# A change to a kernel

A Trainium2 kernel in raw Bass. Each change is traced through the code before it is run; then its result is given, and at the end why.

## The inputs

From the reference program:

~~~python
D_MODEL = 1024
BATCH = 1
SEQ = 512
DEPTH = 2
CHUNK = 64
Q_BLOCK = 128
DSA_Q_BLOCK = 64
ROPE_THETA = 10000.0
HEAD_DIM = 64
LN_EPS = 1e-5
DIFF_HEADS = 4
DIFF_V_DIM = 2 * HEAD_DIM
DSA_HEADS = 8
IDX_HEADS = 4
DSA_TOPK_MAX = 256
IDX_W_SCALE = (IDX_HEADS * HEAD_DIM) ** -0.5
FOX_HEADS = 8
N_BRANCH = 3
BRANCH_WIDTH = 512
N_EXPERTS = 32
N_GROUPS = 4
EXPERTS_PER_GROUP = N_EXPERTS // N_GROUPS
TOP_K = 2
D_EXPERT = 512
MOE_BLOCK = 128
DEEPNORM_ALPHA = (2 * DEPTH) ** 0.25
DEEPNORM_BETA = (8 * DEPTH) ** -0.25
DIFF_QK_WIDTH = DIFF_HEADS * 2 * HEAD_DIM
DIFF_V_WIDTH = DIFF_HEADS * DIFF_V_DIM
DSA_WIDTH = DSA_HEADS * HEAD_DIM
IDX_Q_WIDTH = IDX_HEADS * HEAD_DIM
FOX_WIDTH = FOX_HEADS * HEAD_DIM
IN_SPLITS = (DIFF_QK_WIDTH, DIFF_QK_WIDTH, DIFF_V_WIDTH,
             DSA_WIDTH, DSA_WIDTH, DSA_WIDTH,
             IDX_Q_WIDTH, HEAD_DIM, IDX_HEADS,
             FOX_WIDTH, FOX_WIDTH, FOX_WIDTH, FOX_HEADS,
             N_BRANCH * D_MODEL)
def setup_inputs(seed: int = 0) -> dict:
    key = jax.random.key(seed)
    ks = jax.random.split(key, 20)
    def nrm(k, shape, scale):
        return jax.random.normal(k, shape, jnp.float32) * scale
    x = nrm(ks[0], (BATCH, SEQ, D_MODEL), 1.0)
    offset = jax.random.randint(ks[1], (BATCH, 1), 0, SEQ, dtype=jnp.int32)
    positions = offset + jnp.arange(SEQ, dtype=jnp.int32)[None, :]
    return {
        'x': x,
        'positions': positions,
        'ln_in_g': 1.0 + nrm(ks[2], (D_MODEL,), 0.02),
        'ln_in_b': nrm(ks[3], (D_MODEL,), 0.02),
        'w_in': nrm(ks[4], (DEPTH, D_MODEL, IN_WIDTH), D_MODEL ** -0.5),
        'b_forget': 3.0 + nrm(ks[5], (DEPTH, FOX_HEADS), 0.5),
        'diff_lam': nrm(ks[6], (DEPTH, 4, HEAD_DIM), 0.1),
        'diff_norm_g': 1.0 + nrm(ks[7], (DEPTH, DIFF_V_DIM), 0.02),
        'w_br': nrm(ks[8], (DEPTH, N_BRANCH, BRANCH_WIDTH, D_MODEL),
                    BRANCH_WIDTH ** -0.5 * DEEPNORM_BETA),
        'w_o': nrm(ks[9], (DEPTH, D_MODEL, D_MODEL), D_MODEL ** -0.5 * DEEPNORM_BETA),
        'ln1_g': 1.0 + nrm(ks[10], (DEPTH, D_MODEL), 0.02),
        'ln1_b': nrm(ks[11], (DEPTH, D_MODEL), 0.02),
        'w_router': nrm(ks[12], (D_MODEL, N_EXPERTS), D_MODEL ** -0.5),
        'b_router': nrm(ks[13], (N_EXPERTS,), 0.01),
        'w_gate': nrm(ks[14], (DEPTH, N_EXPERTS, D_MODEL, D_EXPERT), D_MODEL ** -0.5),
        'w_up': nrm(ks[15], (DEPTH, N_EXPERTS, D_MODEL, D_EXPERT), D_MODEL ** -0.5),
        'w_down': nrm(ks[16], (DEPTH, N_EXPERTS, D_EXPERT, D_MODEL),
                      D_EXPERT ** -0.5 * DEEPNORM_BETA),
        'ln2_g': 1.0 + nrm(ks[17], (DEPTH, D_MODEL), 0.02),
        'ln2_b': nrm(ks[18], (DEPTH, D_MODEL), 0.02),
    }
def setup_inputs(seed=0):
    import zlib
    import numpy as np
    out = dict(_drawn_inputs(seed))
    spreads = {}
    factors = {'diff_norm_g': 3.552}
    for name, (base, spread) in spreads.items():
        noise = np.random.default_rng([zlib.crc32(name.encode()), seed]).standard_normal(out[name].shape)
        drawn = base * np.exp(spread * noise) if base else spread * noise
        out[name] = __import__('jax').numpy.asarray(drawn.astype(out[name].dtype))
    for name, factor in factors.items():
        out[name] = (out[name] * factor).astype(out[name].dtype)
    return out
~~~

## The kernel

This version passes the check below. Parts that the changes do not touch are left out, as marked.

~~~python
import math
from contextlib import ExitStack
import numpy as np
import concourse.bass as bass
from concourse import mybir
ALU = mybir.AluOpType
ACT = mybir.ActivationFunctionType
AX = mybir.AxisListType
F32 = mybir.dt.float32
BF16 = mybir.dt.bfloat16
I32 = mybir.dt.int32
U32 = mybir.dt.uint32
P = 128
T = 512
NT = T // P
D = 1024
KD = D // P
DEPTH = 2
HD = 64
# ... lines 20 to 23 left out
NEG = -1e30
TAKEN = -3e38
TOPK = 128
NEXP = 32
NGRP = 4
EPG = NEXP // NGRP
# ... lines 30 to 35 left out
COL = dict(dq=0, dk=512, dv=1024, sq=1536, sk=2048, sv=2560, iq=3072, ik=3328, iw=3392,
           fq=3396, fk=3908, fv=4420, ff=4932, g=4940)
BRANCHES = ("f", "d", "s")
# ... lines 39 to 41 left out
CAP = 80
NOV = (2 * T - 1) // CAP
OVQ = (T - 1) // CAP
NBLK = NEXP + NOV
NPAIR = NEXP // 2
RING = 6
# ... lines 48 to 53 left out
    def __init__(self, book, name, sem, turns=NPAIR):
        self.book, self.sem, self.turns = book, sem, turns
# ... lines 56 to 58 left out
        book.live[name] = self.n
    def tick(self, key=None, by=1):
        s = self.book.scope
        self.n[s] += by
        if key is not None:
            self.marks[key] = (s, self.n[s])
        return by
# ... lines 66 to 79 left out
    def at(self, key, l=0, i=NPAIR - 1):
        s, n = self.marks.get(key, ("pre", 0))
        return self.value(s, n, l, i)
    def start(self, l=0, i=0):
        return self.value(self.book.scope if self.book.scope == "pair" else "layer", 0, l, i)
    def now(self, l=0, i=NPAIR - 1):
        return self.value(self.book.scope, self.n[self.book.scope], l, i)
class Book:
    def __init__(self):
        self.totals, self.marks, self.live, self.where, self.scope = {}, {}, {}, {}, "pre"
# ... lines 90 to 96 left out
        self.full = Signal(book, f"bank{b}", full)
        self.read = read
def trunk(nc, book, ins, out):
    (x, positions, ln_in_g, ln_in_b, w_in, b_forget, diff_lam, diff_norm_g, w_br, w_o, ln1_g, ln1_b,
     w_router, b_router, w_gate, w_up, w_down, ln2_g, ln2_b,
     c_f32, c_bf16, c_lam) = ins
    C = CAP
    x_rows = nc.dram_tensor("x_rows", [NBLK * C, D], F32).ap()
    y_rows = nc.dram_tensor("y_rows", [NBLK * C, D], F32).ap()
    with ExitStack() as ctx:
# ... lines 107 to 111 left out
        bank = [Bank(book, b, ps[:, b, :], ctx.enter_context(nc.semaphore(f"bank{b}_full")),
                     ctx.enter_context(nc.semaphore(f"bank{b}_read"))) for b in range(8)]
# ... lines 114 to 118 left out
        ident, perm, tri, ones = (cf[:, i * P:(i + 1) * P] for i in range(4))
        iota_e = cf[:, 4 * P:4 * P + NEXP]
        iota_g = cf[:, 4 * P + NEXP:4 * P + 2 * NEXP]
# ... lines 122 to 127 left out
        br = sb("br", [P, NEXP])
        w_ff = sb("w_ff", [P, KD, 8])
        b_f = sb("b_f", [8, 1])
        lamv = sb("lamv", [P, 4, HD])
        lamw = sb("lamw", [P, 8])
        laminit = sb("laminit", [P, 2])
        norm_g = sb("norm_g", [P, P])
        iw = sb("iw", [P, NT, IDX_H])
        small = sb("small", [P, 64])
        stats = sb("stats", [P, NT, 2, 6])
        moments = sb("moments", [P, NT, 2])
        rstd = sb("rstd", [P, NT])
        scr = sb("scr", [P, 18176])
# ... lines 141 to 152 left out
        ptb = scr[:, 14336:16384].rearrange("p (n w) -> p n w", n=2)
# ... lines 154 to 160 stand in the diff
        onorm = [sb("onorm0", [P, P])[:, :], sb("onorm1", [P, P])[:, :]]
        ln_g, ln_b = scr[:, 4096:5120], scr[:, 5120:6144]
# ... lines 163 to 165 left out
        xT = [scr[:, 10240 + n * KD * C:10240 + (n + 1) * KD * C].rearrange("p (k c) -> p k c", c=C) for n in range(2)]
        hid = [scr[:, 11520 + n * 384:11520 + n * 384 + FE * C].rearrange("p (k c) -> p k c", c=C) for n in range(2)]
        act_g = [scr[:, 12288 + n * 512:12288 + n * 512 + FE * C].rearrange("p (k c) -> p k c", c=C) for n in range(2)]
        RT = 14336
        aff = scr[:, RT:RT + 128].rearrange("p (t e) -> p t e", e=NEXP)
        sel = scr[:, RT + 128:RT + 256].rearrange("p (t e) -> p t e", e=NEXP)
        srt = scr[:, RT + 256:RT + 384].rearrange("p (g e) -> p g e", e=EPG)
        gsc = scr[:, RT + 384:RT + 416].rearrange("p (t g) -> p t g", g=8)
        gtop = scr[:, RT + 416:RT + 448].rearrange("p (t g) -> p t g", g=8)
        gidx = scr[:, RT + 448:RT + 480].bitcast(U32).rearrange("p (t g) -> p t g", g=8)
        gidf = scr[:, RT + 480:RT + 484]
        etop = scr[:, RT + 484:RT + 516].rearrange("p (t g) -> p t g", g=8)
        eidx = scr[:, RT + 516:RT + 548].bitcast(U32).rearrange("p (t g) -> p t g", g=8)
        eidf = scr[:, RT + 548:RT + 556].rearrange("p (k t) -> p k t", k=2)
        hot = scr[:, RT + 560:RT + 816].rearrange("p (k t e) -> p k t e", k=2, e=NEXP)
        both = scr[:, RT + 816:RT + 944].rearrange("p (t e) -> p t e", e=NEXP)
        gm = scr[:, RT + 944:RT + 1072].rearrange("p (t e) -> p t e", e=NEXP)
        tmp = scr[:, RT + 1072:RT + 1200].rearrange("p (t e) -> p t e", e=NEXP)
        cum = scr[:, RT + 1200:RT + 1232]
        ovc = scr[:, RT + 1232:RT + 1264]
        base = scr[:, RT + 1264:RT + 1296]
        k8 = [scr[:, RT + 1296 + 8 * i:RT + 1304 + 8 * i].rearrange("p (k t) -> p k t", k=2) for i in range(8)]
        wts, rank, quo, bas, slotf, r8a, r8b, wsum = k8
        slot = scr[:, RT + 1360:RT + 1368].bitcast(U32).rearrange("p (k t) -> p k t", k=2)
        ovt = scr[0:1, RT + 1368:RT + 1368 + NOV * NEXP].rearrange("p (j e) -> p j e", e=NEXP)
        schedf = scr[0:1, RT + 1368 + NOV * NEXP:RT + 1368 + NOV * NEXP + 1 + NOV]
        wts_keep = sb("wts_keep", [P, 2, NT])
# ... lines 193 to 207 left out
        x_land = signal("x_land")
        pos_land = signal("pos_land")
        zero_land = signal("zero_land")
        small_land = signal("small_land")
        ln_land = signal("ln_land")
        out_land = signal("out_land")
        land = [signal(f"land{s}", NPAIR - 1) for s in range(RING)]
        dve_seq = signal("dve_seq")
        act_seq = signal("act_seq")
        pool_seq = signal("pool_seq")
        moments_ready = signal("moments_ready")
        rstd_ready = signal("rstd_ready")
        h_ready = signal("h_ready")
# ... lines 221 to 224 left out
        lam_prod = signal("lam_prod")
# ... lines 226 to 237 left out
        xin_land = [signal(f"xin_land{n}") for n in range(2)]
# ... lines 239 to 253 left out
        pieces = ["idx"]
# ... lines 255 to 269 left out
        with nc.Block() as block:
# ... lines 271 to 279 left out
            def alone(eng):
                eng.sem_inc(idle, 1)
# ... lines 282 to 285 left out
            def overflow(eng, l, body):
# ... lines 287 to 294 left out
                book.scope = "tail"
                eng.reg_add(blocks_before[eng.engine], blocks_before[eng.engine], n_over)
# ... lines 297 to 332 stand in the diff
                            parts = [(w_in[one, :, COL["iq"]:COL["iw"]].rearrange("o (k p) c -> p (o k) c", p=P),
# ... lines 334 to 363 left out
            def _(pe):
# ... lines 365 to 367 left out
                def free(b, l=0, i=0):
                    pe.wait_ge(bank[b].read, bank[b].full.now(l, i))
                def filled(ins, b, key):
                    book.where[key] = b
# ... lines 372 to 388 stand in the diff
                    free(b, l)
# ... lines 390 to 432 left out
                    pe.wait_ge(small_land.sem, small_land.at("all", l))
# ... lines 434 to 456 left out
                        pe.wait_ge(cum_ready.sem, cum_ready.at("cum", l))
# ... lines 458 to 517 left out
                        filled(nc.tensor.transpose(bank[b].t[:, 0:P], onorm[n % 2], ident), b, ("on", n))
# ... lines 519 to 549 left out
                def output(l):
# ... lines 551 to 553 left out
                    for t in range(NT):
                        for half in range(2):
                            b = 4 + (2 * t + half) % 4
                            free(b, l)
                            for k in range(KD):
                                w = cols(in_slot["wo0" if k < KB else "wo1"], KB)
# ... lines 560 to 565 stand in the diff
                            in_sbuf(2 * (t % 2) + half, (key, t, half), l)
# ... lines 567 to 574 left out
                    pe.wait_ge(hot_ready.sem, hot_ready.at("hot", l))
# ... lines 576 to 581 left out
                def turn_rows(n, b0, fill):
                    for half in range(2):
                        for k in range(4):
                            kd = 4 * half + k
                            ins = nc.tensor.transpose(bank[b0 + half].t[:, k * C:(k + 1) * C],
                                                      xin[n][:, kd * P:(kd + 1) * P], ident[0:C, 0:C])
                        fill(ins, half)
# ... lines 589 to 595 left out
                def down(n, s, half, bnk):
                    w = cols(s, FE)
                    for f in range(FE):
# ... lines 599 to 613 stand in the diff
                            free(b, l, i)
                            up(n, s, b, lambda ins: filled(ins, b, ("gu", n, m)))
                    def down_(n):
                        s = 3 * n + 2
                        pe.wait_ge(land[s].sem, land[s].at(("first", s), l) + i * land[s].total["pair"])
                        in_sbuf(3 + 2 * n, ("gu", n, 1), l, i)
# ... lines 620 to 630 stand in the diff
                    for half in range(2):
                        for k in range(4):
                            kd = 4 * half + k
# ... lines 634 to 645 left out
                pe.wait_ge(const_land.sem, const_land.at("all"))
# ... lines 647 to 652 left out
                with pe.Fori(0, DEPTH) as l:
# ... lines 654 to 658 left out
                    for br_ in BRANCHES:
                        queries_keys_values(br_, l)
                        attention(br_, l)
# ... lines 662 to 669 stand in the diff
                    book.scope = "tail"
                    for b in range(8):
                        pe.wait_ge(bank[b].read, bank[b].full.now(l))
# ... lines 673 to 675 left out
            def _(act):
                rope_n = [0]
                def filled(b, key, l=0, i=NPAIR - 1):
                    act.wait_ge(bank[b].full.sem, bank[b].full.at(key, l, i))
                def in_sbuf(b, key, l=0, i=NPAIR - 1):
                    act.wait_ge(bank[b].read, bank[b].full.at(key, l, i))
                def copy(dst, b, src, scale=1.0):
                    nc.scalar.activation(dst, src, ACT.Copy, scale=scale).then_inc(bank[b].read, 1)
                def take_hT(key, l=0):
                    for t in range(NT):
                        for half in range(2):
                            b = 2 * (t % 2) + half
                            filled(b, (key, t, half), l)
                            copy(hT[:, 4 * half:4 * half + 4, tok(t)], b,
                                 bank[b].t.rearrange("p (k c) -> p k c", c=P))
# ... lines 691 to 751 left out
                def gates(br, l):
                    for c in range(KD):
                        b = c % 2
                        filled(b, ("g", br, c), l)
                        if c >= 2:
# ... lines 757 to 766 stand in the diff
                    rope_n[0] = 0
                    act.wait_ge(h_ready.sem, h_ready.start(l))
                    act.wait_ge(dve_seq.sem, dve_seq.at("trig"))
# ... lines 770 to 780 left out
                    act.wait_ge(lam_prod.sem, lam_prod.at("lam", l))
                    nc.scalar.activation(lamw[:, 4:6], lamw[:, 2:4], ACT.Exp).then_inc(lam_exp.sem, lam_exp.tick("lam"))
# ... lines 783 to 790 left out
                    take_hT("ln1", l)
# ... lines 792 to 802 stand in the diff
                            nc.scalar.activation(act_g[n], bank[b].t[:, 0:FE * C].rearrange("p (k c) -> p k c", c=C),
                                                 ACT.Silu).then_inc(bank[b].read, 1)
                        def y_half(n):
# ... lines 806 to 816 stand in the diff
                        act.wait_ge(over_gu.sem, over_gu.value("over", 1, 0, b))
                        nc.scalar.activation(act_g[0], bank[2].t[:, 0:FE * C].rearrange("p (k c) -> p k c", c=C),
# ... lines 819 to 822 left out
            def _(dve):
                V = nc.vector
                def link(ins, l=0, i=NPAIR - 1, key=None):
                    ins.then_inc(dve_seq.sem, dve_seq.tick(key))
                    dve.wait_ge(dve_seq.sem, dve_seq.now(l, i))
                def filled(b, key, l=0, i=NPAIR - 1):
                    dve.wait_ge(bank[b].full.sem, bank[b].full.at(key, l, i))
# ... lines 830 to 853 stand in the diff
                    V.tensor_tensor(r1, z[r % 2], cos, ALU.mult).then_inc(dve_seq.sem, dve_seq.tick())
# ... lines 855 to 862 left out
                def index_scores(l):
                    m = 0
                    for t in range(1, NT):
                        W = width(t)
                        for hd in range(IDX_H):
# ... lines 868 to 871 left out
                            else:
                                ins = V.scalar_tensor_tensor(score[t], relu[m % 2][:, 0:W], w1, score[t], ALU.mult,
# ... lines 874 to 880 left out
                    dve.wait_ge(small_land.sem, small_land.at("all", l))
# ... lines 882 to 888 left out
                        cum_ready.sem, cum_ready.tick("cum"))
# ... lines 890 to 899 left out
                    dve.wait_ge(lam_exp.sem, lam_exp.at("lam", l))
# ... lines 901 to 904 left out
                def attention(br, l):
# ... lines 906 to 941 left out
                    for n in range(NSTEP + 3):
# ... lines 943 to 948 left out
# ... lines 949 to 954 stand in the diff
                        filled(2 + b, ("br", br, c), l)
                        dst = yT[:, c, :] if br == BRANCHES[0] else prod
                        V.tensor_tensor(dst, gate[b], bank[2 + b].t, ALU.mult).then_inc(bank[2 + b].read, 1)
# ... lines 958 to 962 left out
                def mixer_rows(l):
                    def source(t):
                        for half in range(2):
                            b = 4 + (2 * t + half) % 4
                            filled(b, ("m", t, half), l)
                            hh = h[:, t, half * 512:(half + 1) * 512]
                            V.scalar_tensor_tensor(hh, hh, ALPHA, bank[b].t, ALU.mult, ALU.add).then_inc(
                                bank[b].read, 1)
                            in_sbuf(b, ("m", t, half), l)
# ... lines 972 to 1034 stand in the diff
                    L(V.tensor_tensor(r8a, r8a, eidf, ALU.add))
                    L(V.scalar_tensor_tensor(slotf, quo, -float(C), rank, ALU.mult, ALU.add))
# ... lines 1037 to 1043 stand in the diff
                    V.tensor_copy(sched[:, :], schedf).then_inc(sched_ready.sem, sched_ready.tick("sched"))
                def combine(l):
                    def source(t):
                        n = t % 2
                        dve.wait_ge(got_land[n].sem, got_land[n].at(t, l))
                        link(V.tensor_scalar(got[n][1], got[n][1], wts_keep[:, 1, t:t + 1], None, ALU.mult), l)
                        link(V.scalar_tensor_tensor(got[n][0], got[n][0], wts_keep[:, 0, t:t + 1], got[n][1],
                                                    ALU.mult, ALU.add), l)
                        V.scalar_tensor_tensor(h[:, t, :], h[:, t, :], ALPHA, got[n][0], ALU.mult, ALU.add).then_inc(
                            got_used.sem, got_used.tick(t))
                        dve.wait_ge(got_used.sem, got_used.now(l))
# ... lines 1055 to 1060 stand in the diff
                link(V.tensor_scalar(r2, z[0], 1 / (2 * math.pi), MAGIC, ALU.mult, ALU.add))
                link(V.tensor_scalar(r2, r2, MAGIC, None, ALU.subtract))
# ... lines 1063 to 1066 left out
                link(V.tensor_tensor(z[1], z[1], r2, ALU.add))
# ... lines 1068 to 1086 stand in the diff
                                    (IDX_H * HD) ** -0.5, None, ALU.mult).then_inc(bank[b_iw].read, 1)
# ... lines 1088 to 1095 stand in the diff
                    r = 3
                    for br_ in BRANCHES:
# ... lines 1098 to 1102 left out
                        attention(br_, l)
# ... lines 1104 to 1115 stand in the diff
                            filled(b, ("gu", n, 1), l, i)
                            V.tensor_tensor(hid[n], act_g[n], bank[b].t[:, 0:FE * C].rearrange(
                                "p (k c) -> p k c", c=C), ALU.mult).then_inc(bank[b].read, 1)
                        def y_half(n):
# ... lines 1120 to 1130 stand in the diff
                        dve.wait_ge(y_stored[n].sem, y_stored[n].at("y", l))
# ... lines 1132 to 1146 left out
            def _(pool):
# ... lines 1148 to 1162 left out
                def load_rows(l, n, blk, i=NPAIR - 1):
                    pool.dma_start(xin[n], x_rows[blk, :]).then_inc(xin_land[n].sem, xin_land[n].tick("x", 16))
# ... lines 1165 to 1168 left out
                pool.wait_ge(pool_seq.sem, pool_seq.now())
                alone(pool)
# ... lines 1171 to 1176 stand in the diff
                    n, rest = divmod(dst.shape[0], P)
                    pool.dma_start(dst[0:n * P, :].rearrange("(n p) d -> p n d", p=P),
                                   zero_row.unsqueeze(1).to_broadcast([P, n, D])).then_inc(
                        zero_land.sem, zero_land.tick("all", 16))
                    if rest:
                        pool.dma_start(dst[n * P:, :], zero_row[0:rest, :]).then_inc(
                            zero_land.sem, zero_land.tick("all", 16))
                count_blocks(pool)
                with pool.Fori(0, DEPTH) as l:
# ... lines 1186 to 1201 left out
                    pool.wait_ge(h_ready.sem, h_ready.at(("ln1", NT - 1), l))
                    alone(pool)
                    norm_params("ln2", ln2_g, ln2_b, l)
                    pool.wait_ge(zero_land.sem, zero_land.at("all"))
# ... lines 1206 to 1212 left out
                                in_=h[:, t, :], in_offset=None).then_inc(scattered.sem, scattered.tick("all", 16))
                    pool.wait_ge(scattered.sem, scattered.at("all", l))
                    alone(pool)
                    load_rows(l, 0, slice(0, C))
# ... lines 1217 to 1222 stand in the diff
                                pool.wait_ge(bank[b].read, bank[b].full.at(("y", n, half), l, i))
# ... lines 1224 to 1232 stand in the diff
                    book.scope = "tail"
# ... lines 1234 to 1239 stand in the diff
                        pool.wait_ge(over_ye.sem, over_ye.value("over", 1, 0, b))
# ... lines 1241 to 1283 left out
    lam = [0.8 - 0.6 * math.exp(-0.3 * l) for l in range(DEPTH)]
# ... lines 1285 to 1291 left out
    book = Book()
# ... lines 1293 to 1302 left out
~~~

## The check

Each version is built for the chip and then run in the instruction-level simulator with its race detector on. The run must end, and the outputs must be finite and agree with the reference within bounds. A version can fail by a data race, a semaphore race, a deadlock, NaN or inf, wrong values, a read of memory that it has not written, or a refusal by the build. The simulator fills memory that was never written with NaN and refuses most reads of bytes that still belong to an earlier tile.

## Change 1, to the kernel above

~~~diff
--- before.py
+++ after.py
@@ -154,7 +154,7 @@
         relu = [scr[:, 14336:14848], scr[:, 14848:15360]]
         ffx, ffe = scr[0:8, 15360:15872], scr[0:8, 15872:16384]
         score = {1: scr[:, 10240:10496], 2: scr[:, 10496:10880], 3: scr[:, 10880:11392]}
-        zero_row = scr[:, 11264:12288]
+        zero_row = scr[:, 8192:9216]
         cT = scr[0:8, 9728:10240]
         keep = scr[:, 16384:17152].bitcast(BF16)
         cos, sin = scr[:, 17152:17664], scr[:, 17664:18176]
@@ -297,36 +297,37 @@
             @block.sync
             def _(sp):
                 book.scope = "pre"
+                sp.dma_start(h[:, :, :], x[0].rearrange("(t p) d -> p t d", p=P)).then_inc(
+                    x_land.sem, x_land.tick("all", 16))
                 for src, dst in ((c_f32, cf[:, :]), (c_bf16, cb[:, :]),
                                  (w_router.rearrange("(k p) e -> p k e", p=P), wr[:, :, :]),
                                  (b_router.partition_broadcast(P), br[:, :]),
                                  (ln_in_g.partition_broadcast(P), ln_g),
                                  (ln_in_b.partition_broadcast(P), ln_b)):
                     sp.dma_start(dst, src).then_inc(const_land.sem, const_land.tick("all", 16))
-                sp.dma_start(h[:, :, :], x[0].rearrange("(t p) d -> p t d", p=P)).then_inc(
-                    x_land.sem, x_land.tick("all", 16))
                 sp.dma_start(r1.bitcast(I32), positions[0].partition_broadcast(P)).then_inc(
                     pos_land.sem, pos_land.tick("all", 16))
                 count_blocks(sp)
                 with sp.Fori(0, DEPTH) as l:
                     book.scope = "layer"
-                    sp.wait_ge(h_ready.sem, h_ready.start(l))
-                    alone(sp)
                     one = bass.ds(l, 1)
-                    for src, dst in (
-                            (w_in[one, :, COL["ff"]:COL["ff"] + 8].rearrange("o (k p) c -> p (o k) c", p=P), w_ff[:, :, :]),
-                            (b_forget[one, :].rearrange("o c -> c o"), b_f[:, :]),
-                            (diff_lam[one].rearrange("o a d -> (o a d)").partition_broadcast(P),
-                             lamv[:, :, :].rearrange("p a d -> p (a d)")),
-                            (c_lam[one, :].rearrange("o c -> (o c)").partition_broadcast(P), laminit[:, :]),
-                            (diff_norm_g[one, :].rearrange("o c -> (o c)").partition_broadcast(P), norm_g[:, :])):
-                        sp.dma_start(dst, src).then_inc(small_land.sem, small_land.tick("all", 16))
                     def multiplied(key, i=NPAIR - 1):
                         b = book.where.get(key, 0)
                         sp.wait_ge(bank[b].full.sem, bank[b].full.at(key, l, i))
                         alone(sp)
                     for n, name in enumerate(pieces):
                         s = in_slot[name]
+                        if n == RING:
+                            sp.wait_ge(h_ready.sem, h_ready.start(l))
+                            alone(sp)
+                            for src, dst in (
+                                    (w_in[one, :, COL["ff"]:COL["ff"] + 8].rearrange("o (k p) c -> p (o k) c", p=P), w_ff[:, :, :]),
+                                    (b_forget[one, :].rearrange("o c -> c o"), b_f[:, :]),
+                                    (diff_lam[one].rearrange("o a d -> (o a d)").partition_broadcast(P),
+                                     lamv[:, :, :].rearrange("p a d -> p (a d)")),
+                                    (c_lam[one, :].rearrange("o c -> (o c)").partition_broadcast(P), laminit[:, :]),
+                                    (diff_norm_g[one, :].rearrange("o c -> (o c)").partition_broadcast(P), norm_g[:, :])):
+                                sp.dma_start(dst, src).then_inc(small_land.sem, small_land.tick("all", 16))
                         if n >= RING:
                             multiplied(last_reader[pieces[n - RING]])
                         if name == "idx":
@@ -372,17 +373,19 @@
                     ins.then_inc(bank[b].full.sem, bank[b].full.tick(key))
                 def in_sbuf(b, key, l=0, i=NPAIR - 1):
                     pe.wait_ge(bank[b].read, bank[b].full.at(key, l, i))
+                def transpose_tile(key, t, l=0):
+                    pe.wait_ge(h_ready.sem, h_ready.at((key, t), l))
+                    for half in range(2):
+                        b = 2 * (t % 2) + half
+                        free(b, l)
+                        for k in range(4):
+                            kd = 4 * half + k
+                            ins = nc.tensor.transpose(bank[b].t[:, k * P:(k + 1) * P],
+                                                      h[:, t, kd * P:(kd + 1) * P], ident)
+                        filled(ins, b, (key, t, half))
                 def transpose_h(key, l=0):
                     for t in range(NT):
-                        pe.wait_ge(h_ready.sem, h_ready.at((key, t), l))
-                        for half in range(2):
-                            b = 2 * (t % 2) + half
-                            free(b, l)
-                            for k in range(4):
-                                kd = 4 * half + k
-                                ins = nc.tensor.transpose(bank[b].t[:, k * P:(k + 1) * P],
-                                                          h[:, t, kd * P:(kd + 1) * P], ident)
-                            filled(ins, b, (key, t, half))
+                        transpose_tile(key, t, l)
                 def project(key, l, weights, M=P):
                     b = turn["pj"] % 4
                     turn["pj"] += 1
@@ -560,6 +563,9 @@
                                 ins = mm(bank[b].t, yT[:, k, tok(t)], w[:, k % KB, half * 512:(half + 1) * 512],
                                          start=(k == 0), stop=(k == KD - 1))
                             filled(ins, b, ("m", t, half))
+                        if t:
+                            transpose_tile("ln1", t - 1, l)
+                    transpose_tile("ln1", NT - 1, l)
                 def transposed(key, l):
                     for t in (NT - 2, NT - 1):
                         for half in range(2):
@@ -599,15 +605,18 @@
                         ins = mm(bank[bnk].t[0:C, :], hid[n][:, f, :], w[:, f, half * 512:(half + 1) * 512],
                                  start=(f == 0), stop=(f == FE - 1))
                     return ins
+                def expert_rows(n, landed_at, l, i=0):
+                    pe.wait_ge(xin_land[n].sem, landed_at)
+                    free(0, l, i)
+                    free(1, l, i)
+                    turn_rows(n, 0, lambda ins, half: filled(ins, half, (book.scope, "x", n, half)))
                 def expert_pair(l, i):
                     def rows(n):
-                        pe.wait_ge(xin_land[n].sem, xin_land[n].start(l, i))
+                        landed_at = xin_land[n].start(l, i)
+                        expert_rows(n, landed_at if n else landed_at + 16, l, i)
+                    def gate_up(n):
                         free(0, l, i)
                         free(1, l, i)
-                        turn_rows(n, 0, lambda ins, half: filled(ins, half, ("x", n, half)))
-                    def gate_up(n):
-                        in_sbuf(0, ("x", n, 0), l, i)
-                        in_sbuf(1, ("x", n, 1), l, i)
                         for m in range(2):
                             s, b = 3 * n + m, 2 + 2 * n + m
                             pe.wait_ge(land[s].sem, land[s].at(("first", s), l) + i * land[s].total["pair"])
@@ -620,11 +629,11 @@
                         for half in range(2):
                             free(6 + half, l, i)
                             filled(down(n, s, half, 6 + half), 6 + half, ("y", n, half))
-                    rows(0)
                     gate_up(0)
                     rows(1)
                     down_(0)
                     gate_up(1)
+                    rows(0)
                     down_(1)
                 def over_block(l, j, b):
                     pe.wait_ge(over_x.sem, over_x.value("over", 16, 0, b))
@@ -662,8 +671,8 @@
                         gated_output(br_, l)
                         turn["pj"] = 0
                     output(l)
-                    transpose_h("ln1", l)
                     route(l)
+                    expert_rows(0, xin_land[0].start(l), l)
                     with pe.Fori(0, NPAIR) as i:
                         book.scope = "pair"
                         expert_pair(l, i)
@@ -757,10 +766,10 @@
                             in_sbuf(2 + b, ("br", br, c - 2), l)
                         nc.scalar.activation(gate[b], bank[b].t, ACT.Sigmoid).then_inc(bank[b].read, 1)
                 book.scope = "pre"
+                take_hT("ln0")
                 act.wait_ge(angle_ready.sem, angle_ready.at("angles"))
                 nc.scalar.activation(sin, z[0], ACT.Sin).then_inc(act_seq.sem, act_seq.tick())
                 nc.scalar.activation(cos, z[1], ACT.Sin).then_inc(act_seq.sem, act_seq.tick("trig"))
-                take_hT("ln0")
                 count_blocks(act)
                 with act.Fori(0, DEPTH) as l:
                     book.scope = "layer"
@@ -792,11 +801,12 @@
                     filled(4, "router", l)
                     nc.scalar.activation(aff, bank[4].t[:, 0:P].rearrange("p (t e) -> p t e", e=NEXP),
                                          ACT.Sigmoid).then_inc(bank[4].read, 1)
+                    def rows(n, i=0):
+                        filled(0, (book.scope, "x", n, 0), l, i)
+                        copy(xT[n][:, 0:4, :], 0, bank[0].t[:, 0:4 * C].rearrange("p (k c) -> p k c", c=C))
+                    rows(0)
                     with act.Fori(0, NPAIR) as i:
                         book.scope = "pair"
-                        def rows(n):
-                            filled(0, ("x", n, 0), l, i)
-                            copy(xT[n][:, 0:4, :], 0, bank[0].t[:, 0:4 * C].rearrange("p (k c) -> p k c", c=C))
                         def silu(n):
                             b = 2 + 2 * n
                             filled(b, ("gu", n, 0), l, i)
@@ -806,11 +816,11 @@
                             filled(6, ("y", n, 0), l, i)
                             act.wait_ge(ysb_free[n].sem, ysb_free[n].start(l, i))
                             copy(ysb[n][:, 0:512], 6, bank[6].t[0:C, :])
-                        rows(0)
                         silu(0)
-                        rows(1)
+                        rows(1, i)
                         y_half(0)
                         silu(1)
+                        rows(0, i)
                         y_half(1)
                     book.scope = "tail"
                     def over_silu(j, b):
@@ -830,24 +840,25 @@
                 def in_sbuf(b, key, l=0, i=NPAIR - 1):
                     dve.wait_ge(bank[b].read, bank[b].full.at(key, l, i))
                 def layer_norm(key, l, source):
-                    for t in range(NT):
-                        source(t)
-                        for half in range(2):
-                            ins = V.bn_stats(stats[:, t, half, :], h[:, t, half * 512:(half + 1) * 512])
-                            ins.then_inc(dve_seq.sem, dve_seq.tick())
-                        dve.wait_ge(dve_seq.sem, dve_seq.now(l))
-                        alone(dve)
-                        V.bn_aggr(moments[:, t, :], stats[:, t, :, :]).then_inc(
-                            moments_ready.sem, moments_ready.tick((key, t)))
-                    if key != "ln0":
-                        dve.wait_ge(ln_land.sem, ln_land.at(key, l))
-                    for t in range(NT):
-                        dve.wait_ge(rstd_ready.sem, rstd_ready.at((key, t), l))
-                        link(V.tensor_scalar(h[:, t, :], h[:, t, :], moments[:, t, 0:1], rstd[:, t:t + 1],
-                                             ALU.subtract, ALU.mult), l)
-                        link(V.tensor_tensor(h[:, t, :], h[:, t, :], ln_g, ALU.mult), l)
-                        V.tensor_tensor(h[:, t, :], h[:, t, :], ln_b, ALU.add).then_inc(
-                            h_ready.sem, h_ready.tick((key, t)))
+                    for t in range(NT + 1):
+                        if t < NT:
+                            source(t)
+                            for half in range(2):
+                                ins = V.bn_stats(stats[:, t, half, :], h[:, t, half * 512:(half + 1) * 512])
+                                ins.then_inc(dve_seq.sem, dve_seq.tick())
+                            dve.wait_ge(dve_seq.sem, dve_seq.now(l))
+                            alone(dve)
+                            V.bn_aggr(moments[:, t, :], stats[:, t, :, :]).then_inc(
+                                moments_ready.sem, moments_ready.tick((key, t)))
+                        if t == 1 and key != "ln0":
+                            dve.wait_ge(ln_land.sem, ln_land.at(key, l))
+                        if t:
+                            u = t - 1
+                            dve.wait_ge(rstd_ready.sem, rstd_ready.at((key, u), l))
+                            link(V.scalar_tensor_tensor(h[:, u, :], h[:, u, :], moments[:, u, 0:1], ln_g,
+                                                        ALU.subtract, ALU.mult), l)
+                            V.scalar_tensor_tensor(h[:, u, :], h[:, u, :], rstd[:, u:u + 1], ln_b,
+                                                   ALU.mult, ALU.add).then_inc(h_ready.sem, h_ready.tick((key, u)))
                 def rope(r, key, src_key, dst, l):
                     zb = book.where.get(src_key, 0)
                     in_sbuf(zb, src_key, l)
@@ -949,6 +960,8 @@
                         if br == "d" and n >= 3:
                             head_norm(n - 3)
                 def gated_sum(br, l):
+                    if br == BRANCHES[0]:
+                        dve.wait_ge(zero_land.sem, zero_land.at("all"))
                     for c in range(KD):
                         b = c % 2
                         in_sbuf(b, ("g", br, c), l)
@@ -972,63 +985,84 @@
                     return source
                 def route(l):
                     L = lambda ins: link(ins, l)
+                    def N(ins):
+                        ins.then_inc(dve_seq.sem, dve_seq.tick())
                     in_sbuf(4, "router", l)
-                    L(V.memset(gsc[:, :, :], NEG))
-                    for t in range(NT):
-                        L(V.tensor_tensor(sel[:, t, :], aff[:, t, :], br[:, :], ALU.add))
+                    N(V.memset(gsc[:, :, :], NEG))
+                    for t in range(NT):
+                        N(V.tensor_tensor(sel[:, t, :], aff[:, t, :], br[:, :], ALU.add))
+                    dve.wait_ge(dve_seq.sem, dve_seq.now(l))
+                    alone(dve)
                     for g in range(NT * NGRP):
-                        alone(dve)
-                        L(V.max(srt[:, g, :], sel.rearrange("p t e -> p (t e)")[:, g * EPG:(g + 1) * EPG]))
+                        N(V.max(srt[:, g, :], sel.rearrange("p t e -> p (t e)")[:, g * EPG:(g + 1) * EPG]))
+                    dve.wait_ge(dve_seq.sem, dve_seq.now(l))
                     L(V.tensor_tensor(gsc[:, :, 0:NGRP], srt[:, :, 0].rearrange("p (t g) -> p t g", g=NGRP),
                                       srt[:, :, 1].rearrange("p (t g) -> p t g", g=NGRP), ALU.add))
-                    for t in range(NT):
-                        alone(dve)
-                        L(V.max(gtop[:, t, :], gsc[:, t, :]))
-                        alone(dve)
-                        L(V.max_index(gidx[:, t, :], gtop[:, t, :], gsc[:, t, :]))
+                    alone(dve)
+                    for t in range(NT):
+                        N(V.max(gtop[:, t, :], gsc[:, t, :]))
+                    dve.wait_ge(dve_seq.sem, dve_seq.now(l))
+                    alone(dve)
+                    for t in range(NT):
+                        N(V.max_index(gidx[:, t, :], gtop[:, t, :], gsc[:, t, :]))
+                    dve.wait_ge(dve_seq.sem, dve_seq.now(l))
                     L(V.tensor_copy(gidf, gidx[:, :, 0]))
                     for t in range(NT):
-                        L(V.tensor_scalar(gm[:, t, :], iota_g, gidf[:, t:t + 1], None, ALU.is_equal))
-                    L(V.tensor_scalar(tmp, gm, -NEG, NEG, ALU.mult, ALU.add))
+                        N(V.tensor_scalar(gm[:, t, :], iota_g, gidf[:, t:t + 1], None, ALU.is_equal))
+                    dve.wait_ge(dve_seq.sem, dve_seq.now(l))
+                    N(V.tensor_scalar(tmp, gm, -NEG, NEG, ALU.mult, ALU.add))
                     L(V.tensor_tensor(sel, sel, gm, ALU.mult))
                     L(V.tensor_tensor(sel, sel, tmp, ALU.add))
-                    for t in range(NT):
-                        alone(dve)
-                        L(V.max(etop[:, t, :], sel[:, t, :]))
-                        alone(dve)
-                        L(V.max_index(eidx[:, t, :], etop[:, t, :], sel[:, t, :]))
+                    alone(dve)
+                    for t in range(NT):
+                        N(V.max(etop[:, t, :], sel[:, t, :]))
+                    dve.wait_ge(dve_seq.sem, dve_seq.now(l))
+                    alone(dve)
+                    for t in range(NT):
+                        N(V.max_index(eidx[:, t, :], etop[:, t, :], sel[:, t, :]))
+                    dve.wait_ge(dve_seq.sem, dve_seq.now(l))
                     for k in range(2):
-                        L(V.tensor_copy(eidf[:, k, :], eidx[:, :, k]))
+                        N(V.tensor_copy(eidf[:, k, :], eidx[:, :, k]))
+                    dve.wait_ge(dve_seq.sem, dve_seq.now(l))
+                    for k in range(2):
                         for t in range(NT):
-                            L(V.tensor_scalar(hot[:, k, t, :], iota_e, eidf[:, k, t:t + 1], None, ALU.is_equal))
+                            N(V.tensor_scalar(hot[:, k, t, :], iota_e, eidf[:, k, t:t + 1], None, ALU.is_equal))
+                    dve.wait_ge(dve_seq.sem, dve_seq.now(l))
                     V.tensor_tensor(both, hot[:, 0], hot[:, 1], ALU.add).then_inc(hot_ready.sem, hot_ready.tick("hot"))
                     for k in range(2):
-                        L(V.tensor_tensor(tmp, hot[:, k], aff, ALU.mult))
-                        L(V.tensor_reduce(wts[:, k, :], tmp, AX.X, ALU.add))
+                        N(V.tensor_tensor((tmp, gm)[k], hot[:, k], aff, ALU.mult))
+                    dve.wait_ge(dve_seq.sem, dve_seq.now(l))
+                    for k in range(2):
+                        N(V.tensor_reduce(wts[:, k, :], (tmp, gm)[k], AX.X, ALU.add))
+                    dve.wait_ge(dve_seq.sem, dve_seq.now(l))
                     L(V.tensor_tensor(wsum[:, 0, :], wts[:, 0, :], wts[:, 1, :], ALU.add))
                     L(V.reciprocal(wsum[:, 1, :], wsum[:, 0, :]))
                     for k in range(2):
-                        L(V.tensor_tensor(wts_keep[:, k, :], wts[:, k, :], wsum[:, 1, :], ALU.mult))
+                        N(V.tensor_tensor(wts_keep[:, k, :], wts[:, k, :], wsum[:, 1, :], ALU.mult))
                     filled(5, "rank", l)
                     for k in range(2):
-                        L(V.tensor_tensor(tmp, hot[:, k], bank[5].t[:, 0:P].rearrange("p (t e) -> p t e", e=NEXP),
-                                          ALU.mult))
-                        L(V.tensor_reduce(rank[:, k, :], tmp, AX.X, ALU.add))
+                        N(V.tensor_tensor((tmp, gm)[k], hot[:, k],
+                                          bank[5].t[:, 0:P].rearrange("p (t e) -> p t e", e=NEXP), ALU.mult))
                     V.tensor_copy(cum, bank[5].t[:, P:P + NEXP]).then_inc(bank[5].read, 1)
+                    dve.wait_ge(dve_seq.sem, dve_seq.now(l))
+                    for k in range(2):
+                        N(V.tensor_reduce(rank[:, k, :], (tmp, gm)[k], AX.X, ALU.add))
                     in_sbuf(5, "rank", l)
                     L(V.tensor_scalar(ovc, cum, float(C), None, ALU.is_gt))
+                    L(V.tensor_scalar(quo, rank, float(C), None, ALU.is_ge))
+                    N(V.tensor_copy(r8b, quo))
                     for q in range(2, OVQ + 1):
-                        L(V.scalar_tensor_tensor(ovc, cum, float(q * C), ovc, ALU.is_gt, ALU.add))
+                        N(V.scalar_tensor_tensor(ovc, cum, float(q * C), ovc, ALU.is_gt, ALU.add))
+                        L(V.scalar_tensor_tensor(quo, rank, float(q * C), quo, ALU.is_ge, ALU.add))
                     L(V.tensor_tensor_scan(cum, zeros[:, 0:NEXP], ovc, 0.0, ALU.add, ALU.add))
                     L(V.tensor_tensor(base, cum, ovc, ALU.subtract))
                     for k in range(2):
                         for t in range(NT):
-                            L(V.tensor_tensor(tmp[:, t, :], hot[:, k, t, :], base, ALU.mult))
-                        L(V.tensor_reduce(bas[:, k, :], tmp, AX.X, ALU.add))
-                    L(V.tensor_scalar(quo, rank, float(C), None, ALU.is_ge))
-                    L(V.tensor_copy(r8b, quo))
-                    for q in range(2, OVQ + 1):
-                        L(V.scalar_tensor_tensor(quo, rank, float(q * C), quo, ALU.is_ge, ALU.add))
+                            N(V.tensor_tensor((tmp, gm)[k][:, t, :], hot[:, k, t, :], base, ALU.mult))
+                    dve.wait_ge(dve_seq.sem, dve_seq.now(l))
+                    for k in range(2):
+                        N(V.tensor_reduce(bas[:, k, :], (tmp, gm)[k], AX.X, ALU.add))
+                    dve.wait_ge(dve_seq.sem, dve_seq.now(l))
                     L(V.scalar_tensor_tensor(r8a, bas, float(NEXP - 1), quo, ALU.add, ALU.add))
                     L(V.tensor_tensor(r8a, r8a, eidf, ALU.subtract))
                     L(V.tensor_tensor(r8a, r8a, r8b, ALU.mult))
@@ -1037,7 +1071,8 @@
                     L(V.scalar_tensor_tensor(slotf, r8a, float(C), slotf, ALU.mult, ALU.add))
                     V.tensor_copy(slot_keep[:, :, :], slotf).then_inc(slot_ready.sem, slot_ready.tick("slot"))
                     for j in range(NOV):
-                        L(V.tensor_scalar(ovt[:, j, :], cum[0:1, :], float(j), None, ALU.is_le))
+                        N(V.tensor_scalar(ovt[:, j, :], cum[0:1, :], float(j), None, ALU.is_le))
+                    dve.wait_ge(dve_seq.sem, dve_seq.now(l))
                     L(V.tensor_reduce(schedf[:, 1:1 + NOV], ovt, AX.X, ALU.add))
                     L(V.tensor_scalar(schedf[:, 1:1 + NOV], schedf[:, 1:1 + NOV], float(NEXP - 1), None, ALU.min))
                     L(V.tensor_copy(schedf[:, 0:1], cum[0:1, NEXP - 1:NEXP]))
@@ -1055,6 +1090,8 @@
                     return source
                 book.scope = "pre"
                 dve.wait_ge(const_land.sem, const_land.at("all"))
+                dve.wait_ge(x_land.sem, x_land.at("all"))
+                layer_norm("ln0", 0, lambda t: None)
                 dve.wait_ge(pos_land.sem, pos_land.at("all"))
                 link(V.tensor_copy(z[0], r1.bitcast(I32)))
                 link(V.tensor_scalar(z[0], z[0], inv_freq, None, ALU.mult))
@@ -1068,19 +1105,12 @@
                 link(V.tensor_scalar(z[1], z[1], -PI_LO, PI_LO, ALU.max, ALU.min))
                 V.tensor_scalar(z[0], z[0], -PI_LO, PI_LO, ALU.max, ALU.min).then_inc(
                     angle_ready.sem, angle_ready.tick("angles"))
-                dve.wait_ge(x_land.sem, x_land.at("all"))
-                layer_norm("ln0", 0, lambda t: None)
                 dve.wait_ge(act_seq.sem, act_seq.at("trig"))
                 link(V.tensor_scalar(sin, sin, sign_half, None, ALU.mult), key="trig")
                 dve.wait_ge(pool_seq.sem, pool_seq.at("zeros"))
                 count_blocks(dve)
                 with dve.Fori(0, DEPTH) as l:
                     book.scope = "layer"
-                    dve.wait_ge(small_land.sem, small_land.at("all", l))
-                    pairs = lamv[:, :, :].rearrange("p (a b) d -> p a b d", b=2)
-                    link(V.tensor_tensor(pairs[:, :, 0, :], pairs[:, :, 0, :], pairs[:, :, 1, :], ALU.mult), l)
-                    V.tensor_reduce(lamw[:, 2:4], pairs[:, :, 0, :], AX.X, ALU.add).then_inc(
-                        lam_prod.sem, lam_prod.tick("lam"))
                     b_iw = book.where.get("iw", 0)
                     filled(b_iw, "iw", l)
                     V.tensor_scalar(iw[:, :, :], bank[b_iw].t[:, 0:NT * IDX_H].rearrange("p (t c) -> p t c", c=IDX_H),
@@ -1088,8 +1118,12 @@
                     in_sbuf(b_iw, "iw", l)
                     for r, (key, dst) in enumerate((("iq0", iqT[:, 0, :]), ("iq1", iqT[:, 1, :]), ("ik", ikT))):
                         rope(r, key, key, dst, l)
-                    dve.wait_ge(zero_land.sem, zero_land.at("all"))
                     index_scores(l)
+                    dve.wait_ge(small_land.sem, small_land.at("all", l))
+                    pairs = lamv[:, :, :].rearrange("p (a b) d -> p a b d", b=2)
+                    link(V.tensor_tensor(pairs[:, :, 0, :], pairs[:, :, 0, :], pairs[:, :, 1, :], ALU.mult), l)
+                    V.tensor_reduce(lamw[:, 2:4], pairs[:, :, 0, :], AX.X, ALU.add).then_inc(
+                        lam_prod.sem, lam_prod.tick("lam"))
                     forget_sums(l)
                     lambdas(l)
                     pick_keys(l)
@@ -1104,12 +1138,13 @@
                         gated_sum(br_, l)
                     layer_norm("ln1", l, mixer_rows(l))
                     route(l)
+                    def rows(n, i=0):
+                        filled(1, (book.scope, "x", n, 1), l, i)
+                        V.tensor_copy(xT[n][:, 4:8, :], bank[1].t[:, 0:4 * C].rearrange(
+                            "p (k c) -> p k c", c=C)).then_inc(bank[1].read, 1)
+                    rows(0)
                     with dve.Fori(0, NPAIR) as i:
                         book.scope = "pair"
-                        def rows(n):
-                            filled(1, ("x", n, 1), l, i)
-                            V.tensor_copy(xT[n][:, 4:8, :], bank[1].t[:, 0:4 * C].rearrange(
-                                "p (k c) -> p k c", c=C)).then_inc(bank[1].read, 1)
                         def hidden(n):
                             b = 3 + 2 * n
                             in_sbuf(b - 1, ("gu", n, 0), l, i)
@@ -1120,11 +1155,11 @@
                             filled(7, ("y", n, 1), l, i)
                             dve.wait_ge(ysb_free[n].sem, ysb_free[n].start(l, i))
                             V.tensor_copy(ysb[n][:, 512:1024], bank[7].t[0:C, :]).then_inc(bank[7].read, 1)
-                        rows(0)
                         hidden(0)
-                        rows(1)
+                        rows(1, i)
                         y_half(0)
                         hidden(1)
+                        rows(0, i)
                         y_half(1)
                     book.scope = "tail"
                     for n in range(2):
@@ -1171,6 +1206,8 @@
                 pool.wait_ge(const_land.sem, const_land.at("all"))
                 alone(pool)
                 inverse_roots("ln0")
+                pool.wait_ge(land[RING - 1].sem, land[RING - 1].at(pieces[RING - 1]))
+                alone(pool)
                 G.memset(zero_row, 0.0).then_inc(pool_seq.sem, pool_seq.tick())
                 pool.wait_ge(pool_seq.sem, pool_seq.now())
                 for dst in (x_rows, y_rows[NEXP * C:, :]):
@@ -1217,6 +1254,12 @@
                     load_rows(l, 1, slice(C, 2 * C))
                     with pool.Fori(0, NPAIR) as i:
                         book.scope = "pair"
+                        pool.wait_ge(bank[1].full.sem, bank[1].full.start(l, i))
+                        alone(pool)
+                        load_rows(l, 0, bass.ds((i * 2 + 2) * C, C), i)
+                        pool.wait_ge(bank[1].full.sem, bank[1].full.at(("pair", "x", 1, 1), l, i))
+                        alone(pool)
+                        load_rows(l, 1, bass.ds((i * 2 + 3) * C, C), i)
                         for n in range(2):
                             for half in range(2):
                                 b = 6 + half
@@ -1224,9 +1267,6 @@
                                 alone(pool)
                             pool.dma_start(y_rows[bass.ds((i * 2 + n) * C, C), :], ysb[n]).then_inc(
                                 y_stored[n].sem, y_stored[n].tick("y", 16))
-                            pool.wait_ge(bank[1].full.sem, bank[1].full.at(("x", n, 1), l, i))
-                            alone(pool)
-                            load_rows(l, n, bass.ds((i * 2 + n + 2) * C, C), i)
                         for n in range(2):
                             pool.wait_ge(y_stored[n].sem, y_stored[n].now(l, i))
                             pool.sem_inc(ysb_free[n].sem, ysb_free[n].tick())
@@ -1234,6 +1274,8 @@
                     for n in range(2):
                         pool.wait_ge(xin_land[n].sem, xin_land[n].now(l))
                         alone(pool)
+                    pool.wait_ge(bank[1].full.sem, bank[1].full.at(("pair", "x", 0, 1), l))
+                    alone(pool)
                     def over_rows(j, b):
                         pool.dma_start(xin[0], x_rows[bass.ds(j * C + NEXP * C, C), :]).then_inc(
                             over_x.sem, over_x.tick(by=16))
~~~

### Trace

1. Hunks in order.
- `zero_row` moves from `scr` 11264:12288 to 8192:9216.
- sp: `x` loads first. The `h_ready.start(l)` wait and the small loads move to `n == RING`.
- pe: `transpose_tile` is split out, and `output` interleaves the `ln1` transposes (banks 0-3) with its own banks 4-7.
- pe: `expert_rows` is new. The rows for n=0 are made once before the pair loop, then at the end of each pair for the next one (banks 0/1, `xin`, `xin_land`).
- act and dve: `rows(0)` moves in the same way. `take_hT("ln0")` precedes the Sin pair.
- dve: `layer_norm` is pipelined by one tile with two fused operations. `zero_land` is awaited in the first `gated_sum`. `route` is batched with `N`, using `tmp` and `gm`. The lambda work moves behind `index_scores`.
- pool: it waits for `land[RING - 1]` before the zero memset. The `xin` reloads come earlier in the pair, and one more wait comes after the loop.

2. `zero_row` at 8192:9216. `score` (10240:11392) and `cT` (9728:10240) are disjoint from it. So the `zero_land` wait removed before `index_scores` no longer guards `score`. The first `gated_sum` waits for `zero_land` before it writes `yT`. The other owners of 8192:9216 stand on left-out lines, so nothing more can be shown here.

3. sp prefetch. In layer 1 the first six pieces go out without `h_ready.start(l)`. Could they overwrite weights of the last experts? The pair and overflow loads with their waits are left out, so this stays undecided. Pool's wait on `land[5]` at layer 0 needs only sp's first six pieces, and those wait for nothing printed, so no cycle arises.

4. Does the pipelined `layer_norm` deadlock? On `ln1`:
- dve does source 0 and source 1, waits for `ln_land`, then for rstd 0, and normalises tile 0.
- pe does output 0 and output 1, then waits for `h_ready` of (`ln1`, 0).
- The first two outputs suffice for dve to get there. The middle trip, t=2, has output 2 followed by transpose 1, which needs source 2 only. The last, t=4 on dve, normalises tile 3 with no source.
- `rstd_ready` is keyed per tile, and the body of `inverse_roots` is left out.

No cycle shows in the printed lines.

5. Arithmetic of the fused pair: (h - mean) * g, then * rstd + b. This equals ((h - mean) * rstd) * g + b. The first is linked before the second reads it, and each `[P,1]` scalar is fp32 in SBUF. The final write of tile u is followed by work on tile u+1 or later. This closes.

6. `route` batching.
- The `sel` adds and the `gsc` memset are awaited before `V.max`.
- The sixteen maxima write separate `srt` rows and are awaited before the add.
- `max` and `max_index` are separated by a wait.
- The k=0/1 products use `tmp` and `gm`. `gm` was last read by the `sel` multiply, which is linked.
- `N(V.tensor_copy(r8b, quo))` reads `quo`, which the q=2 step rewrites. Between them stands `N` of `ovc`. With q=2 the write to `quo` follows with no wait after that read, and its own read of `quo` needs only the linked `is_ge`.
- `L` of `quo` also waits for the preceding `ovc`, since `now` counts every tick.

The `wts_keep` products are not awaited at once, but later links cover them. This likely closes.

7. Now `xin_land`. Who loads `xin[0]` first? Pool, in layer scope after `scattered`: `load_rows(l, 0, slice(0, C))`, with `xin_land[n].tick("x", 16)`. No printed line ticks it in the pre scope. So at layer 0 the semaphore stands at 0 when the layer starts, at 16 once this load lands, and each pair then adds 16.

8. The signal helper reads `def start(self, l=0, i=0): return self.value(self.book.scope if self.book.scope == "pair" else "layer", 0, l, i)`. In pair scope it gives the count at the start of pair i, with the layer ticks included: 16 at i=0. In layer scope it gives the count with zero ticks of the layer. `sp.wait_ge(h_ready.sem, h_ready.start(l))` relies on exactly this meaning, "before anything in this layer".

9. Pair trips on pe.
- i=0: `landed_at` = 16. `rows(1)` waits for 16 on `xin_land[1]`, the load of block 1, which is right. `rows(0)` waits for 32 on `xin_land[0]`, the reload of block 2, which is right.
- i=7: 16 + 7*16 = 128 for n=1, and 144 for n=0.
- i=15: 256 and 272. Pool's sixteenth reload of slot 0 gives 16 + 256 = 272, consistent.

So the `+ 16` stands for the load that `start` excludes.

10. The call before the loop is `expert_rows(0, xin_land[0].start(l), l)`. `book.scope` is still "layer" there, since `book.scope = "pair"` is set only inside the Fori body. At l=0 the value is 0 with no pre ticks, so `pe.wait_ge(xin_land[n].sem, landed_at)` passes at once. At l=1 it equals everything of layer 0, which was also reached long before. The 16 of this layer's first load is not demanded.

11. Does another wait order it? Next come `free(0)` and `free(1)`, which wait for act's reads of earlier contents of banks 0/1. pe waits on `hot_ready` in `route`. Pool's load comes after `slot_ready`, the scatters and `scattered`, and dve produces the slots only after pe's "rank" matmuls. Nothing in that chain leads back to pe before the transposes. So `turn_rows` reads `xin[0]` while the DMA into it is still unissued or in flight. The Trainium skill's DMA page says that only the full completion increment tells that the data has landed, and here it is not awaited.

12. Does a later wait hide it? Pool's reload at i=0 waits for `bank[1].full.start(l, i)`, which counts the layer-scope fill. That orders reload 2 behind pe's read. It does not order pe's read behind the first load. The first load itself has no wait on pe's transposes either, so the two accesses are unordered in both directions.

13. Weighing. The missing 16 on `xin_land[0]` occurs on every schedule at layer 0: a pe read of `xin[0]` against a DMA write that nothing orders. Stale rows for expert 0 would give wrong values, but the race detector should meet the unordered pair first. Never-written memory is less likely, as the deciding `xin` line is left out and the neighbouring buffers lie in reused `scr`. The prefetch in step 3 and the `zero_row` alias in step 2 are only possible faults. The forecast is a data race.

Verdict before the run: it fails with a data race (chance of passing: 5 in 100).

### Result

The version failed with a data race.

~~~text
RaceCondition: Single-core race (core 0)
WRITE(scr) without proper synchronization with prior op READ(scr) which is PE instruction #1486, but this WRITE is only synchronized with PE instructions through #1485. The current op is SDMA packets on SWDGE queue 0 (qPoolDynamic) engines 0,1,2,3,4,5,6,7,8,9,10,11,12,13,14,15 (#16 on engine 0).
Prior Instruction I-3201 :  PE Matmult wait:S[bank1_read]>=R[PE_tmp_3138] out=[dt.float32@ps_set:[[4096, 128], [1, 80]]] in=[dt.float32@cf_set:[[587, 80], [1, 80]], dt.float32@scr_set:[[18176, 80], [1, 128]]] start_tensor_calc=True stop_tensor_calc=True is_transpose=True tile_size=(128, 128) tile_position=(0, 0) 
Current Instruction I-8136 :  PL DMACopy out=[dt.float32@scr_set:[[18176, 80], [1, 1024]]] in=[dt.float32@x_rows_set:[[1024, 80], [1, 1024]]] queue=qPoolDynamic mode=Copy oob_is_err=True cce_op=AluOpType.bypass single_packet=False ant_dge_precooked=False  update:S[xin_land0]+=16
~~~

## Trying a fix

Step 10 found it: `expert_rows(0, xin_land[0].start(l), l)` omits the layer's first 16. PE #1486, I-3201, reads `scr` over 80 partitions; Pool's I-8136 writes there, ordered only through #1485, and its `xin_land0` increment was never awaited. The caller must demand it; `expert_pair` already adds 16.

~~~diff
--- before.py
+++ after.py
@@ -673,5 +673,5 @@
                     output(l)
                     route(l)
-                    expert_rows(0, xin_land[0].start(l), l)
+                    expert_rows(0, xin_land[0].start(l) + 16, l)
                     with pe.Fori(0, NPAIR) as i:
                         book.scope = "pair"
~~~

PE now waits for 16 in layer 0 and 288 in layer 1, the counts that the first load reaches, so its transposes follow the landed rows. Pool's load needs `scattered`, whose chain needs only PE's earlier rank matmuls, so no cycle arises. The remaining risks lie later: `xT` and banks 0/1 at the overflow blocks, and layer 1's weight prefetch over slots whose readers stand on left-out lines. A pass is more likely than not. Chance of passing: 72 in 100.

The patched version passed the check.

The pass confirms that the awaited count was the whole fault the check met, and the patch cures it: PE now demands this layer's first load. The increment was not wholly unawaited in the failing version: PE's wait for 32 at the end of layer 0's first pair counts it, but that wait comes after the read. Nothing of the change is given up, since the row transposes still stand ahead of the loop. The forecast's risks at the overflow blocks and in layer 1's prefetch did not show in the simulator; the patched version was not run on a chip.

## Why change 1 failed

The rule that decides the case is the code's own `start` helper: in layer scope it counts no tick of the current layer, in pair scope it counts all of the layer-scope ticks. Before the change `rows(0)` stood inside the pair, where `xin_land[n].start(l, i)` already included the first load, 16 at the first trip of layer 0. A chip could transpose old rows too; not run there.

The trace in hindsight. The forecast of a data race was right. Step 10 decided it, with steps 8 and 9 supplying the counts. Steps 11 and 12 rested partly on left-out lines: the end of PE's `route`, and Pool's waits before the scatter. The message supports them by synchronising the DMA only through PE #1485. The patched version differs from the failing one in one line, so in the simulator its pass settles, for these inputs and the paths that ran, the doubts left in step 3 (early weight loads in layer 1) and step 2 (other users of the `zero_row` bytes).

To carry over. When a wait is hoisted out of a loop and its value comes from a scope-dependent helper such as `start`, recompute the number in the new scope and check that it includes the DMA whose data is read next.
